# A change to a kernel

A Trainium2 kernel in raw Bass. Each change is traced through the code before it is run; then its result is given, and at the end why.

## The inputs

From the reference program:

~~~python
D_MODEL = 1024
BATCH = 1
SEQ = 256
DEPTH = 2
DEC_BATCH = 1
DEC_SEQ = 32
PAST_LEN = 128
CHUNK = 64
Q_BLOCK = 128
HEAD_DIM = 64
ROPE_THETA = 10000.0
N_HEADS_A = 4
N_KV_A = 2
WINDOW_A = 128
N_HEADS_B = 4
N_IDX_HEADS = 4
IDX_DIM = 64
TOPK_MAX = 256
N_HEADS_C = 4
N_HEADS_D = 4
Q_LORA = 256
KV_LORA = 128
NOPE_DIM = 64
ROPE_DIM = 32
V_DIM_D = 64
D_MIX = (N_HEADS_A + N_HEADS_B + N_HEADS_C) * HEAD_DIM + N_HEADS_D * V_DIM_D
D_FF = 2816
DN_ALPHA = (2 * DEPTH) ** 0.25
DN_BETA = (8 * DEPTH) ** -0.25
LN_EPS = 1e-5
RMS_EPS = 1e-6
IN_SPLITS = (
    N_HEADS_A * HEAD_DIM, N_KV_A * HEAD_DIM, N_KV_A * HEAD_DIM,
    N_HEADS_B * HEAD_DIM, HEAD_DIM, HEAD_DIM,
    N_IDX_HEADS * IDX_DIM, IDX_DIM, N_IDX_HEADS,
    N_HEADS_C * HEAD_DIM, N_HEADS_C * HEAD_DIM, N_HEADS_C * HEAD_DIM,
    Q_LORA, KV_LORA, ROPE_DIM,
)
D_IN = sum(IN_SPLITS)
kernel_name = 'hybrid_streaming_encoder_step'
_drawn_inputs = setup_inputs
def setup_inputs(seed: int = 0) -> dict:
    key = jax.random.key(seed)
    ks = jax.random.split(key, 24)
    def nrm(k, shape, scale):
        return jax.random.normal(k, shape, jnp.float32) * scale
    win = min(WINDOW_A, PAST_LEN)
    return {
        'x_prompt': nrm(ks[0], (BATCH, SEQ, D_MODEL), 1.0),
        'x_sample': nrm(ks[1], (DEC_BATCH, DEC_SEQ, D_MODEL), 1.0),
        'cache_a_k': nrm(ks[2], (DEPTH, DEC_BATCH, win, N_KV_A, HEAD_DIM), 1.0),
        'cache_a_v': nrm(ks[3], (DEPTH, DEC_BATCH, win, N_KV_A, HEAD_DIM), 1.0),
        'cache_b_k': nrm(ks[4], (DEPTH, DEC_BATCH, PAST_LEN, HEAD_DIM), 1.0),
        'cache_b_v': nrm(ks[5], (DEPTH, DEC_BATCH, PAST_LEN, HEAD_DIM), 1.0),
        'cache_b_kidx': nrm(ks[6], (DEPTH, DEC_BATCH, PAST_LEN, IDX_DIM), 1.0),
        'cache_c_k': nrm(ks[7], (DEPTH, DEC_BATCH, PAST_LEN, N_HEADS_C, HEAD_DIM), 1.0),
        'cache_c_v': nrm(ks[8], (DEPTH, DEC_BATCH, PAST_LEN, N_HEADS_C, HEAD_DIM), 1.0),
        'cache_d_ckv': nrm(ks[9], (DEPTH, DEC_BATCH, PAST_LEN, KV_LORA), 1.0),
        'cache_d_krope': nrm(ks[10], (DEPTH, DEC_BATCH, PAST_LEN, ROPE_DIM), 1.0),
        'ln_g': 1.0 + nrm(ks[11], (DEPTH, 3, D_MODEL), 0.02),
        'ln_b': nrm(ks[12], (DEPTH, 3, D_MODEL), 0.02),
        'ffn_gate': nrm(ks[13], (DEPTH, 2, D_MODEL, D_FF), D_MODEL ** -0.5),
        'ffn_up': nrm(ks[14], (DEPTH, 2, D_MODEL, D_FF), D_MODEL ** -0.5),
        'ffn_down': nrm(ks[15], (DEPTH, 2, D_FF, D_MODEL), DN_BETA * D_FF ** -0.5),
        'w_in': nrm(ks[16], (DEPTH, D_MODEL, D_IN), D_MODEL ** -0.5),
        'attn_sinks': nrm(ks[17], (DEPTH, N_HEADS_A), 0.5),
        'g_cq': 1.0 + nrm(ks[18], (DEPTH, Q_LORA), 0.02),
        'g_ckv': 1.0 + nrm(ks[19], (DEPTH, KV_LORA), 0.02),
        'w_uq': nrm(ks[20], (DEPTH, Q_LORA, N_HEADS_D * (NOPE_DIM + ROPE_DIM)), Q_LORA ** -0.5),
        'w_ukv': nrm(ks[21], (DEPTH, KV_LORA, N_HEADS_D * (NOPE_DIM + V_DIM_D)), KV_LORA ** -0.5),
        'w_o': nrm(ks[22], (DEPTH, D_MIX, D_MODEL), DN_BETA * D_MIX ** -0.5),
    }
def setup_inputs(seed=0):
    import zlib
    import numpy as np
    out = dict(_drawn_inputs(seed))
    spreads = {}
    factors = {'cache_c_k': 4.801,
     'cache_d_krope': 3.36,
     'attn_sinks': 54.134,
     'g_cq': 8.0,
     'g_ckv': 2.867}
    for name, (base, spread) in spreads.items():
        noise = np.random.default_rng([zlib.crc32(name.encode()), seed]).standard_normal(out[name].shape)
        drawn = base * np.exp(spread * noise) if base else spread * noise
        out[name] = __import__('jax').numpy.asarray(drawn.astype(out[name].dtype))
    for name, factor in factors.items():
        out[name] = (out[name] * factor).astype(out[name].dtype)
    return out
~~~

## The kernel

This version passes the check below. Parts that the changes do not touch are left out, as marked.

~~~python
from contextlib import ExitStack
import concourse.bass as bass
from concourse import mybir
ALU = mybir.AluOpType
ACT = mybir.ActivationFunctionType
F32 = mybir.dt.float32
F32R = mybir.dt.float32r
BF16 = mybir.dt.bfloat16
AX_X = mybir.AxisListType.X
P = 128
DEPTH = 2
D_MODEL, D_FF = 1024, 2816
SEQ, DEC, PAST = 256, 32, 128
TOK = SEQ + DEC
KEYS = TOK + PAST
SKEYS = PAST + DEC
KD = D_MODEL // P
KF = D_FF // P
HD = 64
Q_LORA, KV_LORA, ROPE_D = 256, 128, 32
# ... lines 21 to 23 left out
DN_ALPHA = (2 * DEPTH) ** 0.25
LN_EPS, RMS_EPS = 1e-5, 1e-6
HIDE = -1e30
TAKEN = -3e38
CH = 2048
GU_CHUNKS = KF
DOWN_SPLIT = (8, 8, 6)
DOWN_CHUNKS = 4 * len(DOWN_SPLIT)
FFN_CHUNKS = GU_CHUNKS + DOWN_CHUNKS
TM_CHUNKS, FM_CHUNKS = 2, 9
MIX_CHUNKS = TM_CHUNKS + FM_CHUNKS + 1
WO_CHUNKS = 4
FFN0_AT, MIX_AT = 0, FFN_CHUNKS
WO_AT = MIX_AT + MIX_CHUNKS
FFN1_AT = WO_AT + WO_CHUNKS
LAYER_CHUNKS = FFN1_AT + FFN_CHUNKS
TM_AT = MIX_AT + 2
POOL_LOW = tuple(range(WO_AT, FFN1_AT))
NRAW, NSPLIT = 3, 3
TURN, ALONE = 6, 4
TURNS = (GU_CHUNKS - ALONE) // TURN
assert TURNS * TURN + ALONE == GU_CHUNKS and TURN % NRAW == 0 and TURN % NSPLIT == 0
EARLY = (0, 1, 2, 3, 4)
EARLY_FFN, EARLY_MIX = 2, 2
BY_DVE = 3
ZW = SEQ + DEC + 2
assert LAYER_CHUNKS % NRAW == 0 and LAYER_CHUNKS % NSPLIT == 0
def fm_local(i):
    return MIX_AT + i + (TM_CHUNKS if i >= 2 else 0)
def fm_chunk(local):
    return local - MIX_AT - (TM_CHUNKS if local >= TM_AT else 0)
def chunk_width(local):
    for at in (FFN0_AT, FFN1_AT):
        if at + GU_CHUNKS <= local < at + FFN_CHUNKS:
            return DOWN_SPLIT[(local - at - GU_CHUNKS) % 3] * 256
    if TM_AT <= local < TM_AT + TM_CHUNKS:
        return 4 * V_TOK
    if MIX_AT <= local < WO_AT - 1:
        return 8 * P * len(FM_TILES[fm_chunk(local)])
    if local == WO_AT - 1:
        return 2 * 3 * P + 512
    return CH
QI, QB, QA, QC = 0, 2, 4, 6
KI, KB, KA, CKV, KC, KR = 0, 1, 2, 3, 4, 6
FM_TILES = ((0, 1), (2, 3), (4, 5), (6, 7), (8, 9), (10, 11), (12,), (13,), (14,))
TILES, PAIRS = 15, 6
T_QI, T_KK, T_KA, T_KC, T_QC, T_QA, T_CQ, T_CKV, T_QB = 0, 2, 3, 4, 6, 8, 10, 12, 13
ROPES = ((T_QI, QI), (T_KK, None), (T_QA, QA), (T_QB, QB))
ROPED = 5
# ... lines 73 to 84 left out
def encoder_program(nc, weights, x_in, ln_gb, rms_g, sinks, k_cache, v_cache, tables, mats, masks, kr_tables,
                    out_y, out_k, out_ka, out_v, out_vs, out_va):
    ctx = ExitStack()
    with ctx:
# ... lines 89 to 102 left out
        hT, _ = sb("hT", [P, KD, TOK])
# ... lines 104 to 114 left out
        gb, _ = sb("gb", [P, DEPTH, 3, 2, KD])
        rg, _ = sb("rg", [P, DEPTH, 3])
        snk, _ = sb("snk", [P, DEPTH, 9])
# ... lines 118 to 124 left out
        rstd, _ = sb("rstd", [P, TOK])
# ... lines 126 to 135 left out
        minus_mean, e = sb("minus_mean", [P, TOK], offset=e)
# ... lines 137 to 166 left out
        ps = ctx.enter_context(nc.psum_tensor("ps", [P, 8, 512], F32))
# ... lines 168 to 179 left out
        def sem(name):
            return ctx.enter_context(nc.semaphore(name))
# ... lines 182 to 188 left out
        zeros_ready = sem("zeros_ready")
        first_high, first_low = sem("first_high"), sem("first_low")
        second_high, second_low = sem("second_high"), sem("second_low")
        high_ready = sem("high_ready")
        low_ready = sem("low_ready")
        chunk_used = sem("chunk_used")
        x_high_ready, x_low_ready = sem("x_high_ready"), sem("x_low_ready")
        h_ready = sem("h_ready")
        silu_ready, gated_ready = sem("silu_ready"), sem("gated_ready")
        hid_high_ready, hid_low_ready = sem("hid_high_ready"), sem("hid_low_ready")
        tile6_ready = sem("tile6_ready")
        z_ready = sem("z_ready")
        zsq_ready = sem("zsq_ready")
        zsq_added = sem("zsq_added")
        zsum_ready, zsqsum_ready = sem("zsum_ready"), sem("zsqsum_ready")
        all_squares_ready = sem("all_squares_ready")
        mean_ready, stat_ready = sem("mean_ready"), sem("stat_ready")
        zx_high_ready, zx_low_ready = sem("zx_high_ready"), sem("zx_low_ready")
        mean_copied = sem("mean_copied")
        columns_ready, half_low_ready = sem("columns_ready"), sem("half_low_ready")
        early_read, early_scaled = sem("early_read"), sem("early_scaled")
# ... lines 210 to 216 stand in the diff
        swapped, swap_read = sem("swapped"), sem("swap_read")
        rows_turned = [sem(f"rows_turned{parity}") for parity in range(2)]
        roped = sem("roped")
        squares_merged = sem("squares_merged")
        latent_squared, latent_summed = sem("latent_squared"), sem("latent_summed")
        latent_rstd_ready, latent_ready = sem("latent_rstd_ready"), sem("latent_ready")
        latent_high_ready, latent_low_ready = sem("latent_high_ready"), sem("latent_low_ready")
        d_projected = sem("d_projected")
        d_copied = sem("d_copied")
        logits_ready, relu_ready, scored = sem("logits_ready"), sem("relu_ready"), sem("scored")
        topk_done = sem("topk_done")
        scores_ready, max_ready, sink_ready = sem("scores_ready"), sem("max_ready"), sem("sink_ready")
        exp1_ready, exp_ready, probs_ready = sem("exp1_ready"), sem("exp_ready"), sem("probs_ready")
        transposed = sem("transposed")
        t_copied_act, t_copied_dve = sem("t_copied_act"), sem("t_copied_dve")
        c_scores_ready, c_log_ready = sem("c_scores_ready"), sem("c_log_ready")
        softplus_ready = sem("softplus_ready")
        c_high_ready, c_low_ready = sem("c_high_ready"), sem("c_low_ready")
        kr_roped, kr_projected, kr_copied, k_shared = sem("kr_roped"), sem("kr_projected"), sem("kr_copied"), sem("k_shared")
        c_sum_ready, c_weights_ready = sem("c_sum_ready"), sem("c_weights_ready")
        weighted_ready = sem("weighted_ready")
        o_high_ready, o_low_ready = sem("o_high_ready"), sem("o_low_ready")
        part_ready, part_added = sem("part_ready"), sem("part_added")
        wo_ready = sem("wo_ready")
        act_link, dve_link, pe_link, pool_link = sem("act_link"), sem("dve_link"), sem("pe_link"), sem("pool_link")
        def ge(eng, semaphore, value):
            if value > 0:
                eng.wait_ge(semaphore, value)
        def first_part(chunk0, pair):
            return chunk0[:, 4 * P * pair:4 * P * pair + 4 * P]
        def gate_bank(t):
            return 2 if t == 3 else (0, 6, 4)[t % 3]
        def down_bank(q):
            return (6, 4)[q % 2]
        def turned(r):
            return cq_x[:, :, :] if r == 1 else relu_l[:, 0:2 * TOK].rearrange("p (j t) -> p j t", j=2)
        def turned_count(l, r):
            return 4 * 16 * (2 * l + r // 2 + 1)
        def last_bank(j):
            return (0, 1, 6, 7, 4)[j - BY_DVE]
        def sums_whole(n):
            return n in EARLY and n % 3 != 1
        def whole_before(n):
            return sum(sums_whole(m) for m in range(n))
        def squares_added(n, q):
            return 2 * n + q
        def stat_banks(n):
            return ps[:, 2, 0:TOK], ps[:, 3, 0:TOK]
        def next_chunks(n):
            return (n // 3 + (n % 3 == 2)) * LAYER_CHUNKS + (MIX_AT, FFN1_AT, FFN0_AT)[n % 3]
        def early_before(n):
            return EARLY.index(n)
        def by_pool(c):
            return c % LAYER_CHUNKS in POOL_LOW and c > 1
        def landed(c):
            return 16 * (c // NRAW + (c % NRAW > 0))
        def hidden(tensor, t, m):
            if isinstance(m, int):
                return tensor[:, t, :]
            return tensor[:, bass.ds(TURN * m + t, 1), :].rearrange("p o n -> p (o n)")
        def c_parts(h):
            return c_z[:, h, 0:256], c_z[:, h, 288:416], c_z[:, h, 256:288], c_z[0:32, h, 416:448]
        def o_halves(name):
            k = 2 * WO_ROW[name]
            return (oc_high[:, :, :], oc_low[:, :, :]) if name == "C" else (x_high[:, k:k + 2, :], x_low[:, k:k + 2, :])
# ... lines 282 to 286 left out
        def _(sp):
            def load(l, local, m):
# ... lines 289 to 292 left out
                if c >= NRAW:
                    sp.wait_ge(low_ready, TURN * m + (c - NRAW + 1))
                if local in (TM_AT + NRAW, TM_AT + NRAW + 1):
                    sp.wait_ge(v_parts_ready, l + 1)
                sp.dma_start(raw[:, local % NRAW, 0:n], src).then_inc(raw_landed[c % NRAW], 16)
            def turn_rows(l, r):
                sp.wait_ge(proj_copied, TILES * l + ROPES[r][0] + 2)
                if r == 2:
                    sp.wait_ge(scored, 3 * l + 1)
                if r == 3:
                    sp.wait_ge(roped, ROPED * l + 3)
                for b in range(4):
                    other = b + 1 - 2 * (b % 2)
                    sp.dma_start(turned(r)[32 * b:32 * b + 32], rope_x[32 * other:32 * other + 32, r % 2, :, :])\
                        .then_inc(rows_turned[r % 2], 16)
            for pair in range(4):
                sp.dma_start(first_part(raw[:, 0, :], pair), first_part(weights[0, 0], pair)).then_inc(first_landed[pair], 16)
                sp.dma_start(hT[:, 2 * pair:2 * pair + 2, :], x_in[:, 2 * pair:2 * pair + 2, :]).then_inc(x_landed[pair], 16)
            for pair in range(4):
                sp.dma_start(first_part(raw[:, 1, :], pair), first_part(weights[0, 1], pair))\
                    .then_inc(second_landed[pair] if pair < 3 else raw_landed[1], 16)
            for l in range(DEPTH):
                local = 2 * int(l == 0)
                while local < LAYER_CHUNKS:
                    if local in (FFN0_AT + ALONE, FFN1_AT + ALONE):
                        with sp.Fori(0, TURNS) as m:
                            for u in range(TURN):
                                load(l, local + u, m)
                        local += TURNS * TURN
                    else:
                        if local == TM_AT + NRAW:
                            turn_rows(l, 0)
                            turn_rows(l, 1)
                        if local == WO_AT:
                            turn_rows(l, 2)
                        if local == WO_AT + 3:
                            turn_rows(l, 3)
# ... lines 330 to 336 stand in the diff
        def _(pool):
            pool.wait_ge(raw_landed[1], 16)
            for dst, src in ((tab, tables), (mat, mats), (gb, ln_gb), (rg, rms_g), (snk, sinks), (kr_tab, kr_tables)):
                pool.dma_start(dst[:], src).then_inc(const_landed, 16)
            pool.dma_start(msk[:, 0:1024], masks[:, 0:1024]).then_inc(const_landed, 16)
            pool.dma_start(rep_bf[:, :], masks[0:32, 1024:1152]).then_inc(const_landed, 16)
            links = [0]
            def link(ins):
                links[0] += 1
                ins.then_inc(pool_link, 1)
                pool.wait_ge(pool_link, links[0])
            def square_sums(n):
                for q in (1, 2):
                    pool.wait_ge(zsq_ready, 5 * n + q + 1)
                    pool.tensor_tensor(zsqsum[:, :, :], zsqsum[:, :, :], zsq[:, :, :], ALU.add).then_inc(zsq_added, 1)
                    pool.wait_ge(zsq_added, squares_added(n, q))
                link(pool.tensor_tensor(zsqsum[:, 0, :], zsqsum[:, 0, :], zsqsum[:, 1, :], ALU.add))
                pool.wait_ge(zsq_ready, 5 * n + 4)
                pool.tensor_tensor(zsqsum[:, 0, :], zsqsum[:, 0, :], zsq[:, 0, :], ALU.add).then_inc(zsqsum_ready, 1)
            def low(l, local):
                c = l * LAYER_CHUNKS + local
# ... lines 358 to 360 left out
                for i in range(4):
                    n = slice(512 * i, 512 * i + 512)
                    ins = pool.tensor_tensor(wl[:, n], r[:, n], wh[:, n].bitcast(F32), ALU.subtract)
                ins.then_inc(low_ready, 1)
            for l in range(DEPTH):
# ... lines 366 to 391 left out
        def _(pe):
# ... lines 393 to 397 left out
            def three(out, wh, wl, xh, xl, first, last):
                pe.matmul(out, wh, xh, start=first, stop=False, skip_group_check=True)
                pe.matmul(out, wh, xl, start=False, stop=False, skip_group_check=True)
                return pe.matmul(out, wl, xh, start=False, stop=last, skip_group_check=True)
# ... lines 402 to 477 left out
            def stats(n):
                if n == 0:
                    pe.wait_ge(const_landed, 8 * 16)
                first = (0 if n not in EARLY else EARLY_MIX if n % 3 == 1 else EARLY_FFN)
                for k in range(first):
                    early_tile(n, k)
                mean, square = stat_banks(n)
                pe.wait_ge(zsum_ready, n + 1)
                if sums_whole(n):
                    pe.matmul(mean, ones, zsum[:, 0, :], start=True, stop=True).then_inc(mean_ready, 1)
                    pe.wait_ge(all_squares_ready, whole_before(n) + 1)
                    pe.matmul(square, ones, zsqsum[:, 0, :], start=True, stop=True).then_inc(stat_ready, 1)
                    for k in range(first, KD):
# ... lines 491 to 497 left out
                pe.matmul(mean, ones, z[:, 7, :], start=False, stop=True, skip_group_check=True).then_inc(mean_ready, 1)
# ... lines 499 to 503 left out
                if n in EARLY:
                    for k in range(first, KD):
                        early_tile(n, k)
            def center_last():
                for j in range(BY_DVE, KD):
                    out = ps[:, last_bank(j), 0:TOK]
                    pe.matmul(out, ident, z[:, j, :], start=True, stop=False, skip_group_check=True)
                    if j == BY_DVE:
                        pe.wait_ge(mean_copied, len(EARLY) + 1)
                    pe.matmul(out, ident, minus_mean[:, :], start=False, stop=True, skip_group_check=True)\
                        .then_inc(last_centered, 1)
# ... lines 515 to 564 left out
            def masked(parts):
                for out, m in parts:
                    first = [P, 2] + list(m.shape[1:])
                    m = m.rearrange("p (o k) -> p o k", o=1) if len(m.shape) == 2 else \
                        m.rearrange("p (o c) k -> p o c k", o=1)
                    yield out, m.to_broadcast(first)
# ... lines 571 to 594 left out
            def scores_d():
# ... lines 596 to 621 left out
                for pairs, last in ((nope, False), (turned, True)):
                    for lo, hi, keys in ((256, 384, slice(TOK, KEYS)), (384, 416, slice(SEQ, TOK))):
                        for (i, g), (q, k) in zip(slots, pairs):
                            rows = 32 * (2 * g + i)
                            mm = pe.matmul(ps[rows:rows + 32, b0, lo:hi], q[:, SEQ:TOK], k[:, keys],
                                           start=False, stop=last, skip_group_check=True)
                mm.then_inc(scores_ready, 1)
            def bcast(m, n):
                return m.rearrange("p (o k) -> p o k", o=1).to_broadcast([P, n, m.shape[-1]])
# ... lines 631 to 748 left out
            def mixer(l):
# ... lines 750 to 781 left out
                def sample_tokens():
                    pe.wait_ge(h_ready, KD * event)
                    for k in range(KD):
                        w = chunk(TM_AT + k // 4)[0].rearrange("p (k n) -> p k n", k=4)[:, k % 4, :]
                        rows = slice(32 * (k % 4), 32 * (k % 4) + 32)
                        mm = pe.matmul(ps[rows, TM_BANK[2], 0:V_TOK], hT[:, k, SEQ:TOK], w, start=(k < 4), stop=(k >= 4),
# ... lines 788 to 849 left out
                def d_queries(j, bank):
                    for k in range(2):
                        last = three(ps[:, bank, 0:TOK], uqh[:, k, j * P:(j + 1) * P], uql[:, k, j * P:(j + 1) * P],
                                     cq_high[:, k, :], cq_low[:, k, :], k == 0, k == 1)
                    return last
                def d_values(bank):
                    for half in range(2):
# ... lines 857 to 861 left out
                        last = pe.matmul(out, xh, ukl[:, 256:512], start=False, stop=True, skip_group_check=True)
                    return last
# ... lines 864 to 913 left out
            for l in range(DEPTH):
# ... lines 915 to 922 left out
        def _(act):
# ... lines 924 to 929 left out
            def high_until(n):
                while split[0] < min(n, DEPTH * LAYER_CHUNKS):
# ... lines 932 to 939 left out
            def ffn(l, i):
# ... lines 941 to 957 left out
                for t in range(ALONE):
                    if f > 0 and t == 0:
                        act.wait_ge(early_scaled, early_before(3 * l + 2 * i - 1) + 1)
                        act.activation(silu_g[:, 0, :], silu_g[:, 0, :], ACT.Silu, bias=shift[:, 0, 1:2]).then_inc(silu_ready, 1)
# ... lines 962 to 974 left out
            def early_high(n, j):
                if n in EARLY:
                    act.activation(zx_high[:, j, 0:TOK], z[:, j, :], ACT.Copy,
                                   scale=gb[:, n // 3, n % 3, 0, j:j + 1]).then_inc(zx_high_ready, 1)
            def early_columns(n):
                return act.activation(zx_high[:, :, TOK:ZW].rearrange("p k c -> p c k"), gb[:, n // 3, n % 3, :, :], ACT.Copy)
            def square(n, q):
# ... lines 982 to 986 left out
                elif q == 0:
# ... lines 988 to 990 left out
                    if n in EARLY:
# ... lines 992 to 1008 left out
                            high_until(next_chunks(n) + NSPLIT)
                        return
                    act.activation(zsq[:, :, :], z[:, 2 * q:2 * q + 2, :], ACT.Square).then_inc(zsq_ready, 1)
                    early_high(n, 2 * q)
                    early_high(n, 2 * q + 1)
            def norm(n):
                l, which = n // 3, n % 3
                act.wait_ge(mean_ready, n + 1)
                act.activation(msq[:, :], stat_banks(n)[0], ACT.Square, scale=1.0 / D_MODEL).then_inc(msq_ready, 1)
                act.activation(minus_mean[:, :], stat_banks(n)[0], ACT.Copy, scale=-1.0 / D_MODEL).then_inc(mean_copied, 1)
                if n in EARLY:
                    high_until(next_chunks(n) + NSPLIT)
                act.wait_ge(var_ready, n + 1)
                link(act.activation(rstd[:, :], var[:, :], ACT.Ln))
                act.activation(rstd[:, :], rstd[:, :], ACT.Exp, scale=-0.5).then_inc(rstd_ready, 1)
                if n < 3 * DEPTH - 1:
                    for j in range(1, KD):
                        act.wait_ge(norm_ready, KD * n + j + 1)
                        act.activation(x_high[:, j, :], z[:, j, :], ACT.Identity,
                                       bias=gb[:, l, which, 1, j:j + 1]).then_inc(x_high_ready, 1)
                        if which > 0 and j == 4:
                            act.preload_act_table_set("silu_and_others")
# ... lines 1031 to 1036 stand in the diff
                                   bias=gb[:, l, which, 1, j:j + 1]).then_inc(h_ready, 1)
                if n in EARLY and which > 0:
                    high_until(next_chunks(n) + NSPLIT + 2)
            def softmax(l, s, scale):
                b1, b0 = SCORES_AT[s], SCORES_AT[s] + 2
                pr, neg, total = prob[:, s % 2, :], neg_m[:, s % 2, :], sums[:, s % 2, :]
                act.wait_ge(max_ready, 2 * (3 * l + s) + 1)
                for h in range(4):
                    ins = act.activation(pr[:, 512 + 256 * h:768 + 256 * h], ps[:, b1 + h // 2, 256 * (h % 2):256 * (h % 2) + 256],
                                         ACT.Exp, bias=neg[:, h:h + 1], scale=scale, accum_out=total[:, h:h + 1])
                ins.then_inc(exp1_ready, 1)
                act.wait_ge(max_ready, 2 * (3 * l + s + 1))
                for h in range(4):
                    act.activation(pr[:, 128 * h:128 * h + 128], ps[:, b0 + h // 2, 128 * (h % 2):128 * (h % 2) + 128],
                                   ACT.Exp, bias=neg[:, 4 + h:5 + h], scale=scale, accum_out=total[:, 4 + h:5 + h])
                if s == 0:
                    act.wait_ge(sink_ready, l + 1)
                    act.activation(sink_e[:, :], top_s[:, :], ACT.Exp)
                act.activation(pr[:, 1536:1696], ps[:, b0, 256:416], ACT.Exp, bias=neg[:, 8:9], scale=scale,
                               accum_out=total[:, 8:9]).then_inc(exp_ready, 1)
            def copy_t(l, s):
                for g in ((0, 1, 2) if s == 0 else (0, 2)):
# ... lines 1059 to 1066 left out
            def mixer(l):
# ... lines 1068 to 1074 left out
                def copy(dst, t, scale=1.0):
                    finished(t)
                    act.activation(dst, ps[:, tile_bank(t), 0:TOK], ACT.Copy, scale=scale).then_inc(proj_copied, 1)
# ... lines 1078 to 1084 left out
                def latent_rstd(r):
                    act.wait_ge(latent_summed, 2 * l + r + 1)
                    out = (msq, var)[r]
                    link(act.activation(out[:, :], ps[:, r, 0:TOK], ACT.Ln, bias=eps[:, :],
                                        scale=1.0 / (Q_LORA, KV_LORA)[r]))
                    act.activation(out[:, :], out[:, :], ACT.Exp, scale=-0.5).then_inc(latent_rstd_ready, 1)
                z4 = ps[:, 2:6, 0:448]
                act.wait_ge(h_ready, KD * (3 * l + 1))
                act.wait_ge(early_scaled, early_before(3 * l) + 1)
                for j in range(2):
                    act.activation(rope_x[:, 0, j, :], silu_g[:, j, :], ACT.Identity,
                                   bias=shift[:, j, 1:2]).then_inc(proj_copied, 1)
# ... lines 1097 to 1129 left out
                link(act.activation(c_z[:, :, :], c_z[:, :, :], ACT.Exp, scale=-1.0))
                act.activation(c_z[:, :, :], c_z[:, :, :], ACT.Ln, bias=1.0).then_inc(c_log_ready, 1)
# ... lines 1132 to 1191 left out
            for pair in range(4):
# ... lines 1193 to 1196 left out
                for j in (2 * pair, 2 * pair + 1):
                    act.activation(x_high[:, j, :], hT[:, j, :], ACT.Copy).then_inc(x_high_ready, 1)
# ... lines 1199 to 1202 left out
            for l in range(DEPTH):
# ... lines 1204 to 1210 left out
        def _(dve):
# ... lines 1212 to 1217 left out
            def low_until(n):
                while split[0] < min(n, DEPTH * LAYER_CHUNKS):
# ... lines 1220 to 1231 left out
            def low_half(c, half, signal=None):
                if c >= DEPTH * LAYER_CHUNKS:
# ... lines 1234 to 1240 left out
                ins = dve.tensor_tensor(wl, r, wh.bitcast(F32), ALU.subtract)
# ... lines 1242 to 1246 left out
            def ffn(l, i):
# ... lines 1248 to 1252 left out
                def gate(t, m=0):
# ... lines 1254 to 1260 left out
                    dve.scalar_tensor_tensor(out=gated[:, t % 2, :], in0=silu_g[:, t % 2, :], scalar=0.5,
                                             in1=ps[:, gate_bank(t) + 1, 0:TOK], op0=ALU.mult, op1=ALU.mult)\
# ... lines 1263 to 1265 left out
                def early_gate():
# ... lines 1267 to 1270 left out
                    for g, out in ((0, silu_g[:, 0, :]), (1, gated[:, 0, :])):
                        ins = dve.scalar_tensor_tensor(out=out, in0=minus_mean[:, :], scalar=shift[:, g, 0:1],
                                                       in1=ps[:, gate_bank(0) + g, 0:TOK], op0=ALU.mult, op1=ALU.add)
                    ins.then_inc(early_read, 1)
                    dve.wait_ge(early_read, early_before(n) + 1)
                    dve.tensor_tensor(silu_g[:, 0, :], silu_g[:, 0, :], rstd[:, :], ALU.mult).then_inc(early_scaled, 1)
                    dve.tensor_scalar(shift[:, 1, 1:2], shift[:, 1, 1:2], 0.5, None, ALU.mult)
                    link(dve.scalar_tensor_tensor(out=gated[:, 0, :], in0=gated[:, 0, :], scalar=0.5, in1=rstd[:, :],
                                                  op0=ALU.mult, op1=ALU.mult))
                    low_until(base + 2 + NSPLIT)
                    dve.wait_ge(silu_ready, f * KF + 1)
                    dve.scalar_tensor_tensor(out=gated[:, 0, :], in0=gated[:, 0, :], scalar=shift[:, 1, 1:2],
                                             in1=silu_g[:, 0, :], op0=ALU.add, op1=ALU.mult).then_inc(gated_ready, 1)
# ... lines 1284 to 1300 left out
            def residual(n, q, used, after):
                ge(dve, h_ready, KD * n)
# ... lines 1303 to 1308 left out
                for tiles in ((2 * q, 2),) if q < 3 else ((6, 1), (7, 1)):
                    at_, count = tiles
# ... lines 1311 to 1314 left out
                    zt, out = z[:, at_:at_ + count, :], ps[:, bank + at_ % 2:bank + at_ % 2 + count, 0:TOK]
                    if n % 3 == 1:
                        dve.tensor_tensor(zt, zt, out, ALU.add).then_inc(z_ready, 1)
                    else:
                        dve.scalar_tensor_tensor(out=zt, in0=hT[:, at_:at_ + count, :], scalar=DN_ALPHA,
                                                 in1=out, op0=ALU.mult, op1=ALU.add).then_inc(z_ready, 1)
                    if at_ == 6:
                        dve.wait_ge(z_ready, 5 * n + 4)
                        ins = dve.tensor_tensor(zsum[:, 0, :], zsum[:, 0, :], z[:, 6, :], ALU.add)
# ... lines 1324 to 1327 left out
                    if at_ == 7 and sums_whole(n):
                        dve.wait_ge(z_ready, 5 * (n + 1))
                        dve.tensor_tensor(zsum[:, 0, :], zsum[:, 0, :], z[:, 7, :], ALU.add).then_inc(zsum_ready, 1)
                        dve.wait_ge(zsqsum_ready, n + 1)
                        dve.wait_ge(zsq_ready, 5 * (n + 1))
                        dve.tensor_tensor(zsqsum[:, 0, :], zsqsum[:, 0, :], zsq[:, 1, :], ALU.add)\
# ... lines 1334 to 1346 left out
                link(dve.tensor_tensor(zsum[:, :, :], z[:, 0:2, :] if q == 1 else zsum[:, :, :], zq, ALU.add))
                if q == 2:
                    link(dve.tensor_tensor(zsum[:, 0, :], zsum[:, 0, :], zsum[:, 1, :], ALU.add))
                if n % 3 != 1:
                    early_low(n, q)
            def early_columns(n):
                dve.tensor_tensor(zx_low[:, :, TOK:ZW].rearrange("p k c -> p c k"), gb[:, n // 3, n % 3, :, :],
                                  zx_high[:, :, TOK:ZW].rearrange("p k c -> p c k").bitcast(F32), ALU.subtract)
            def early_low(n, q):
                if n not in EARLY:
                    return
                l, which = n // 3, n % 3
                if n == q == 0:
                    dve.wait_ge(const_landed, 8 * 16)
                if q == 0 and which != 1:
                    dve.wait_ge(zx_high_ready, KD * early_before(n) + 1)
                    early_columns(n)
                for j in (2 * q, 2 * q + 1):
                    dve.wait_ge(zx_high_ready, KD * early_before(n) + j + 1)
                    dve.scalar_tensor_tensor(out=zx_low[:, j, 0:TOK], in0=z[:, j, :], scalar=gb[:, l, which, 0, j:j + 1],
                                             in1=zx_high[:, j, 0:TOK].bitcast(F32), op0=ALU.mult,
                                             op1=ALU.subtract).then_inc(zx_low_ready, 1)
            def norm(n):
                l, which = n // 3, n % 3
# ... lines 1371 to 1392 stand in the diff
                                             op1=ALU.subtract).then_inc(x_low_ready, 1)
                dve.wait_ge(msq_ready, n + 1)
                dve.wait_ge(stat_ready, n + 1)
                link(dve.scalar_tensor_tensor(out=var[:, :], in0=stat_banks(n)[1], scalar=1.0 / D_MODEL, in1=msq[:, :],
# ... lines 1397 to 1402 stand in the diff
                    low_half(next_chunks(n) + 2, 0, half_low_ready)
# ... lines 1404 to 1415 stand in the diff
                    center(j)
                    if j > 2:
                        low(j - 2)
                    scale(j)
                    if n in EARLY and j == (3 if which == 0 else 4):
# ... lines 1421 to 1426 stand in the diff
                link(ins)
                dve.wait_ge(values_copied, 3 * (l + 1))
                x = v_tok[:, :, V_R:V_TOK].rearrange("p b (h n) -> p b h n", h=2)
                cos, sin = kr_tab[:, 0, :, :], kr_tab[:, 1, :, :]
                for h in range(2):
                    dve.tensor_tensor(kr_a[:, :, h, :], x[:, :, h, :], cos, ALU.mult)
                for h in range(2):
                    ins = dve.tensor_tensor(kr_b[:, :, h, :], x[:, :, 1 - h, :], sin, ALU.mult)
                link(ins)
                dve.tensor_tensor(kr_t[:, :, 0, :], kr_a[:, :, 0, :], kr_b[:, :, 0, :], ALU.subtract)
                dve.tensor_tensor(kr_t[:, :, 1, :], kr_a[:, :, 1, :], kr_b[:, :, 1, :], ALU.add).then_inc(kr_roped, 1)
            def rope_cos(r):
                return qn[:, :, :] if r == 1 else rope_a[:, :, :]
            def rope_first(l, r):
                dve.wait_ge(proj_copied, TILES * l + ROPES[r][0] + 2)
                link(dve.tensor_tensor(rope_cos(r), rope_x[:, r % 2, :, :],
                                       tab[:, 0, 1:2, :].to_broadcast([P, 2, TOK]), ALU.mult))
            def rope_rest(l, r):
                dve.wait_ge(rows_turned[r % 2], turned_count(l, r))
                link(dve.tensor_tensor(rope_b[:, :, :], turned(r),
                                       tab[:, 1, 1:2, :].to_broadcast([P, 2, TOK]), ALU.mult))
# ... lines 1448 to 1450 left out
                if tile is None:
                    cos = rope_cos(r)
                    dve.tensor_tensor(kT[0:64, KI, 0:TOK], cos[0:64, 0, :], rope_b[0:64, 0, :], ALU.add)
                    dve.tensor_tensor(kT[64:128, KB, 0:TOK], cos[64:128, 0, :], rope_b[64:128, 0, :], ALU.add)
                    ins = dve.tensor_tensor(kT[:, KA, 0:TOK], cos[:, 1, :], rope_b[:, 1, :], ALU.add)
                else:
                    if r >= 2:
                        for g in range(2):
                            rows = slice(64 * g, 64 * g + 64)
                            dve.tensor_tensor(qs[rows, r - 2, 64 * g:64 * g + 64].rearrange("p (i t) -> p i t", i=2),
                                              rope_a[rows, :, SEQ:TOK], rope_b[rows, :, SEQ:TOK], ALU.add)
                    ins = dve.tensor_tensor(qT[:, tile:tile + 2, :], rope_a[:, :, :], rope_b[:, :, :], ALU.add)
                ins.then_inc(roped, 1)
                dve.wait_ge(roped, ROPED * l + r + 1)
            def rope_d(l):
                dve.wait_ge(d_copied, 4 * l + 2)
                link(dve.tensor_tensor(rope_a[:, 0, :], rope_x[:, 0, 0, :], tab[:, 0, 0, :], ALU.mult))
                dve.wait_ge(swapped, l + 1)
                dve.tensor_tensor(rope_b[:, 0, :], ps[:, D_SWAP, 0:TOK], tab[:, 1, 0, :], ALU.mult).then_inc(swap_read, 1)
                dve.wait_ge(swap_read, l + 1)
                dve.tensor_tensor(qd_rot[:, :], rope_a[:, 0, :], rope_b[:, 0, :], ALU.add).then_inc(roped, 1)
            s_blk1, s_rest = score[:, 0:256], score[:, 256:416]
            s_blk0, s_smp = s_rest[64:128, 0:128], s_rest[0:32, :]
            def weigh(l, out, mask, relu, h, b, rows):
                w = v_tok[rows, b, W_I + h:W_I + h + 1]
                if h == 0 and mask is None:
                    link(dve.tensor_scalar(out, relu, w, None, ALU.mult))
                else:
                    link(dve.scalar_tensor_tensor(out=out, in0=relu, scalar=w, in1=mask if h == 0 else out,
                                                  op0=ALU.mult, op1=ALU.add))
# ... lines 1481 to 1500 left out
            def choose(first, last):
                for s in top_rounds[first:last]:
# ... lines 1503 to 1505 left out
                if last == len(top_rounds):
                    for rows, a, s in ((slice(0, P), slice(128, 384), s_blk1), (slice(64, P), slice(0, 128), s_blk0),
                                       (slice(0, 32), slice(384, 544), s_smp)):
                        link(dve.tensor_scalar(hide_b[rows, a], s, TAKEN, HIDE, ALU.not_equal, ALU.mult))
                    dve.sem_inc(topk_done, 1)
            def largest(l, s, scale):
                b1, b0 = SCORES_AT[s], SCORES_AT[s] + 2
                sk, neg = snk[:, l, :], neg_m[:, s % 2, :]
                def bound(cols):
                    if s == 0:
                        link(dve.scalar_tensor_tensor(out=top_s[:, cols], in0=top_s[:, cols], scalar=scale, in1=sk[:, cols],
                                                      op0=ALU.mult, op1=ALU.max))
                        return dve.tensor_scalar(neg[:, cols], top_s[:, cols], -1.0, None, ALU.mult)
                    return dve.tensor_scalar(neg[:, cols], top_s[:, cols], -scale, None, ALU.mult)
# ... lines 1520 to 1526 left out
                if s == 0:
                    dve.wait_ge(max_ready, 2 * (3 * l + s + 1))
                    dve.tensor_tensor(top_s[:, :], sk, neg, ALU.add).then_inc(sink_ready, 1)
            def divide(l, s):
                dve.wait_ge(exp_ready, 3 * l + s + 1)
                if s == 0:
                    link(dve.tensor_tensor(sums[:, 0, :], sums[:, 0, :], sink_e[:, :], ALU.add))
                link(dve.reciprocal(recip[:, :], sums[:, s % 2, :]))
                pr = prob[:, s % 2, :]
                for a, n in ((0, 128), (512, 256)):
                    v = pr[:, a:a + 4 * n].rearrange("p (h k) -> p h k", h=4)
                    r = recip[:, 4 * (a == 0):4 * (a == 0) + 4].rearrange("p (h o) -> p h o", o=1).to_broadcast([P, 4, n])
                    dve.tensor_tensor(v, v, r, ALU.mult)
                dve.tensor_scalar(pr[:, 1536:1696], pr[:, 1536:1696], recip[:, 8:9], None, ALU.mult).then_inc(probs_ready, 1)
# ... lines 1541 to 1557 left out
            def early_queries(l):
# ... lines 1559 to 1561 left out
                for j in range(2):
                    ins = dve.scalar_tensor_tensor(out=silu_g[:, j, :], in0=minus_mean[:, :], scalar=shift[:, j, 0:1],
                                                   in1=ps[:, gate_bank(0) + j, 0:TOK], op0=ALU.mult, op1=ALU.add)
                ins.then_inc(early_read, 1)
                dve.wait_ge(early_read, early_before(n) + 1)
                dve.tensor_tensor(silu_g[:, :, :], silu_g[:, :, :],
                                  rstd[:, :].rearrange("p (o t) -> p o t", o=1).to_broadcast([P, 2, TOK]),
                                  ALU.mult).then_inc(early_scaled, 1)
            def mixer(l):
# ... lines 1571 to 1596 left out
                for half in range(2):
                    heads = slice(2 * half, 2 * half + 2)
                    dve.scalar_tensor_tensor(out=c_z[:, heads, :], in0=ps[:, 2 + 2 * half:4 + 2 * half, 0:448], scalar=0.0,
                                             in1=c_z[:, heads, :], op0=ALU.max, op1=ALU.add).then_inc(softplus_ready, 1)
# ... lines 1601 to 1607 left out
                dve.tensor_tensor(cq_sq[:, 0, :], cq_sq[:, 0, :], cq_sq[:, 1, :], ALU.add).then_inc(squares_merged, 1)
# ... lines 1609 to 1619 left out
                for j in range(2):
                    ins = dve.scalar_tensor_tensor(out=cq_x[:, j, :], in0=cq_x[:, j, :], scalar=rg[:, l, j:j + 1],
                                                   in1=msq[:, :], op0=ALU.mult, op1=ALU.mult)
# ... lines 1623 to 1633 left out
                dve.scalar_tensor_tensor(out=kT[:, CKV, 0:TOK], in0=kT[:, CKV, 0:TOK], scalar=rg[:, l, 2:3],
                                         in1=var[:, :], op0=ALU.mult, op1=ALU.mult).then_inc(latent_ready, 1)
# ... lines 1636 to 1668 left out
            def part(l, q):
# ... lines 1670 to 1675 left out
                dve.scalar_tensor_tensor(out=z[:, 2 * q:2 * q + 2, :], in0=hT[:, 2 * q:2 * q + 2, :], scalar=DN_ALPHA,
                                         in1=ps[:, bank:bank + 2, 0:TOK], op0=ALU.mult, op1=ALU.add)\
# ... lines 1678 to 1682 left out
            for j in range(KD):
# ... lines 1684 to 1693 left out
                dve.tensor_tensor(x_low[:, j, :], hT[:, j, :], x_high[:, j, :].bitcast(F32),
# ... lines 1695 to 1703 left out
            for l in range(DEPTH):
# ... lines 1705 to 1710 left out
def _pack_weights(ins, np):
    w = np.zeros((DEPTH, LAYER_CHUNKS, P, CH), np.float32)
# ... lines 1713 to 1726 left out
    for l in range(DEPTH):
# ... lines 1728 to 1755 left out
def _constants(np, bf16):
# ... lines 1757 to 1761 left out
    for which, half in ((0, 16), (1, 32)):
# ... lines 1763 to 1766 left out
        tab[:, 0, which] = np.cos(ang)
        tab[:, 1, which] = sign * np.sin(ang)
        mats[p, which, np.where(p % (2 * half) < half, p + half, p - half)] = 1.0
# ... lines 1770 to 1791 left out
def kernel(**inputs):
# ... lines 1793 to 1800 left out
    gb = np.stack([ins["ln_g"], ins["ln_b"]], 2).reshape(DEPTH, 3, 2, KD, P).transpose(4, 0, 1, 2, 3)
    rg = np.concatenate([ins["g_cq"], ins["g_ckv"]], 1).reshape(DEPTH, 3, P).transpose(2, 0, 1)
    sink = ins["attn_sinks"]
    sinks = np.concatenate([np.broadcast_to(sink, (P, DEPTH, 4)), np.broadcast_to(sink, (P, DEPTH, 4)),
                            np.repeat(sink, 32, axis=1).T[:, :, None]], 2)
    bk, bi, kr = (ins[n][:, 0].transpose(0, 2, 1) for n in ("cache_b_k", "cache_b_kidx", "cache_d_krope"))
    ka = ins["cache_a_k"][:, 0].reshape(DEPTH, PAST, 128).transpose(0, 2, 1)
    kc = ins["cache_c_k"][:, 0].reshape(DEPTH, PAST, 256).transpose(0, 2, 1)
    k_cache = np.stack([np.tile(bi, (1, 2, 1)), np.tile(bk, (1, 2, 1)), ka, ins["cache_d_ckv"][:, 0].transpose(0, 2, 1),
                        kc[:, 0:128], kc[:, 128:256], np.tile(kr, (1, 4, 1))], 2)
    v_cache = np.concatenate([ins["cache_a_v"][:, 0].reshape(DEPTH, PAST, 128), ins["cache_b_v"][:, 0],
                              ins["cache_c_v"][:, 0].reshape(DEPTH, PAST, 256)], 2)
    arrays = {"weights": _pack_weights(ins, np), "x_in": x, "ln_gb": gb, "rms_g": rg, "sinks": sinks,
              "k_cache": k_cache, "v_cache": v_cache, "tables": tab, "mats": mats, "masks": masks, "kr_tables": kr_tab}
    arrays = {k: np.ascontiguousarray(v) for k, v in arrays.items()}
    outs = {"out_y": (P, KD, TOK), "out_k": (DEPTH, P, 7, TOK), "out_ka": (DEPTH, P, 96),
            "out_v": (DEPTH, P, 2, 448), "out_vs": (DEPTH, 32, 448), "out_va": (DEPTH, 96, 128)}
# ... lines 1818 to 1822 left out
    y = r["out_y"].transpose(1, 0, 2).reshape(D_MODEL, TOK).T
    k = r["out_k"].transpose(0, 3, 2, 1)
    v = np.concatenate([r["out_v"].transpose(0, 2, 1, 3).reshape(DEPTH, SEQ, 448), r["out_vs"]], 1)
    ka_s = np.concatenate([r["out_ka"].transpose(0, 2, 1), k[:, SEQ:, KA]], 1)
    va_s = np.concatenate([r["out_va"], v[:, SEQ:, 0:128]], 1)
    def states(s, a_k, a_v):
        n = s.stop - s.start
        kc_ = k[:, s, KC:KC + 2].reshape(DEPTH, 1, n, 4, 64)
        return (a_k.reshape(DEPTH, 1, 128, 2, 64), a_v.reshape(DEPTH, 1, 128, 2, 64), k[:, None, s, KB, 64:128],
                v[:, None, s, V_B:V_B + 64], k[:, None, s, KI, 0:64], kc_,
                v[:, None, s, V_C:V_C + 256].reshape(DEPTH, 1, n, 4, 64), k[:, None, s, CKV], k[:, None, s, KR, 64:96])
# ... lines 1834 to 1836 left out
~~~

## The check

Each version is built for the chip and then run in the instruction-level simulator with its race detector on. The run must end, and the outputs must be finite and agree with the reference within bounds. A version can fail by a data race, a semaphore race, a deadlock, NaN or inf, wrong values, a read of memory that it has not written, or a refusal by the build. The simulator fills memory that was never written with NaN and refuses most reads of bytes that still belong to an earlier tile.

## Change 1, to the kernel above

~~~diff
--- before.py
+++ after.py
@@ -210,7 +210,7 @@
         msq_ready, var_ready = sem("msq_ready"), sem("var_ready")
         rstd_ready = sem("rstd_ready")
         centered, norm_ready = sem("centered"), sem("norm_ready")
-        last_centered = sem("last_centered")
+        last_centered, last_row_ready = sem("last_centered"), sem("last_row_ready")
         values_copied = sem("values_copied")
         v_parts_ready, v_parts_copied, v_added = sem("v_parts_ready"), sem("v_parts_copied"), sem("v_added")
         half_ready, proj_copied = sem("half_ready"), sem("proj_copied")
@@ -330,7 +330,9 @@
                         load(l, local, 0)
                         local += 1
             for pair in range(4):
-                sp.wait_ge(h_ready, KD * (3 * DEPTH - 1) + 2 * pair + 2)
+                sp.wait_ge(h_ready, KD * (3 * DEPTH - 1) + min(2 * pair + 2, KD - 1))
+                if pair == 3:
+                    sp.wait_ge(last_row_ready, 1)
                 sp.dma_start(out_y[:, 2 * pair:2 * pair + 2, :], hT[:, 2 * pair:2 * pair + 2, :]).then_inc(y_stored, 16)
             sp.wait_ge(y_stored, 4 * 16)
         @block.gpsimd
@@ -1031,6 +1033,12 @@
                         if j == (3 if which == 0 else 6):
                             high_until(next_chunks(n) + NSPLIT + 1)
                     high_until(next_chunks(n) + NSPLIT + (n in EARLY))
+                if n == 3 * DEPTH - 1:
+                    for j in range(KD - 1):
+                        act.wait_ge(norm_ready, KD * n + j + 1)
+                        act.activation(hT[:, j, :], z[:, j, :], ACT.Identity, bias=gb[:, l, which, 1, j:j + 1],
+                                       scale=gb[:, l, which, 0, j:j + 1]).then_inc(h_ready, 1)
+                    return
                 for j in range(KD):
                     act.wait_ge(norm_ready, KD * n + j + 1)
                     act.activation(hT[:, j, :], z[:, j, :], ACT.Identity,
@@ -1371,22 +1379,13 @@
                 def center(j):
                     dve.tensor_tensor(z[:, j, :], minus_mean[:, :], z[:, j, :], ALU.add).then_inc(centered, 1)
                 def scale(j):
-                    if n in EARLY or j < BY_DVE:
-                        dve.wait_ge(centered, KD * n + j + 1)
-                        x = z[:, j, :]
-                    else:
-                        dve.wait_ge(last_centered, j - BY_DVE + 1)
-                        x = ps[:, last_bank(j), 0:TOK]
-                    dve.scalar_tensor_tensor(out=z[:, j, :], in0=x, scalar=gb[:, l, which, 0, j:j + 1],
+                    dve.wait_ge(centered, KD * n + j + 1)
+                    dve.scalar_tensor_tensor(out=z[:, j, :], in0=z[:, j, :], scalar=gb[:, l, which, 0, j:j + 1],
                                              in1=rstd[:, :], op0=ALU.mult, op1=ALU.mult).then_inc(norm_ready, 1)
                 def high_first():
-                    if n == 3 * DEPTH - 1:
-                        return
                     dve.wait_ge(norm_ready, KD * n + 1)
                     dve.tensor_scalar(x_high[:, 0, :], z[:, 0, :], gb[:, l, which, 1, 0:1], None, ALU.add)                       .then_inc(x_high_ready, 1)
                 def low(j):
-                    if n == 3 * DEPTH - 1:
-                        return
                     dve.wait_ge(x_high_ready, KD * (n + 1) + j + 1)
                     dve.scalar_tensor_tensor(out=x_low[:, j, :], in0=z[:, j, :], scalar=gb[:, l, which, 1, j:j + 1],
                                              in1=x_high[:, j, :].bitcast(F32), op0=ALU.add,
@@ -1397,6 +1396,9 @@
                                               op0=ALU.mult, op1=ALU.subtract))
                 dve.tensor_scalar(var[:, :], var[:, :], 0.0, LN_EPS, ALU.max, ALU.add).then_inc(var_ready, 1)
                 dve.wait_ge(mean_copied, n + 1)
+                if n == 3 * DEPTH - 1:
+                    last_rows(n)
+                    return
                 center(0)
                 center(1)
                 if n in EARLY:
@@ -1404,12 +1406,6 @@
                 dve.wait_ge(rstd_ready, n + 1)
                 scale(0)
                 high_first()
-                if n not in EARLY:
-                    for j in range(2, BY_DVE):
-                        center(j)
-                    for j in range(1, KD):
-                        scale(j)
-                    return
                 low(0)
                 scale(1)
                 for j in range(2, KD):
@@ -1421,6 +1417,25 @@
                         low_half(next_chunks(n) + 2, 1)
                 low(KD - 2)
                 low(KD - 1)
+            def last_rows(n):
+                def over_rows(m, count):
+                    return m[:, :].rearrange("p (o t) -> p o t", o=1).to_broadcast([P, count, TOK])
+                dve.tensor_tensor(z[:, 0:BY_DVE, :], over_rows(minus_mean, BY_DVE), z[:, 0:BY_DVE, :],
+                                  ALU.add).then_inc(centered, 1)
+                dve.wait_ge(rstd_ready, n + 1)
+                for first, count in ((0, 1), (1, 2), (3, 2), (5, 2), (7, 1)):
+                    if first < BY_DVE:
+                        dve.wait_ge(centered, KD * n + 1)
+                        x = z[:, first:first + count, :]
+                    else:
+                        dve.wait_ge(last_centered, first - BY_DVE + count)
+                        x = ps[:, last_bank(first):last_bank(first) + count, 0:TOK]
+                    dve.tensor_tensor(z[:, first:first + count, :], x, over_rows(rstd, count), ALU.mult)\
+                       .then_inc(norm_ready, count)
+                dve.wait_ge(norm_ready, KD * (n + 1))
+                l, which = n // 3, n % 3
+                dve.tensor_scalar(hT[:, KD - 1, :], z[:, KD - 1, :], gb[:, l, which, 0, KD - 1:KD],
+                                  gb[:, l, which, 1, KD - 1:KD], ALU.mult, ALU.add).then_inc(last_row_ready, 1)
             def key_rotation(l):
                 for rows in (slice(32, 64), slice(64, 128)):
                     ins = dve.memset(v_tok[rows, 2, V_R:V_TOK], 0.0)
~~~

### Trace

1. Inventory, in diff order.
 - A semaphore `last_row_ready` is added.
 - The output loop on `sp` waits for `h_ready` at a capped value, and pair 3 also waits for `last_row_ready`.
 - ACT's `norm` gets a branch for n = 5. It writes `hT` rows 0 to 6 with scale and bias, then returns.
 - DVE's `scale`/`high_first`/`low` lose their cases for n = 5.
 - DVE's `norm` calls `last_rows(n)` and returns after the `mean_copied` wait, and the old non-EARLY block goes.
 - `last_rows` touches `z`, `minus_mean`, `rstd`, `gb`, PSUM banks 0, 1, 6, 7, 4, `hT` row 7, and `centered`, `rstd_ready`, `last_centered`, `norm_ready`, `last_row_ready`.

2. Which n takes which path? `EARLY = (0, 1, 2, 3, 4)` and `3 * DEPTH - 1` is 5, so only n = 5 is outside EARLY. In `scale`, the removed else branch served only n = 5 with j >= 3. The removed returns in `high_first` and `low` served n = 5, which now returns before either call. Norms 0 to 4 keep their instructions.

3. Output waits. KD is 8, so `KD * 5` is 40. The four pairs wait for 40 + min(2, 7) = 42, 44, 46 and 40 + min(8, 7) = 47. ACT adds one per row for `range(7)`, giving 41 to 47. Pair 0 needs rows 0 and 1, which is 42. Pair 2 needs rows 4 and 5, which is 46. Pair 3 reads rows 6 and 7: row 6 is increment 47, and row 7 comes from DVE under `last_row_ready` = 1. `last_row_ready` has a single increment, on the instruction writing row 7. Both reads are covered, and no printed wait asks `h_ready` for 48.

4. `centered` counts. Norms 0 to 4 each centre eight rows, so the value entering n = 5 is 40. The joint instruction over rows 0 to 2 adds one, to 41. The waits for first = 0 and first = 1 both ask for `KD * n + 1` = 41, which that instruction alone supplies when it completes. This matters because the Trainium skill's VectorE page says program order does not make a same-engine read-after-write safe; the semaphore does here.

5. Could the centring overwrite rows still being read? The statistics and squares read `z` before `stat_ready`. DVE has waited for `stat_ready` n + 1 and `mean_copied` n + 1 before calling `last_rows`. PE's `center_last` reads only `z[:, j, :]` for j from 3, so rows 0 to 2 are not its operands. Moving row 2's centring ahead of `rstd_ready` gives no new reader. `minus_mean` is only read by both engines.

6. Banks by hand. `last_bank` is (0, 1, 6, 7, 4) for j = 3..7.
 - first 3, count 2: slice 0:2, rows 3 and 4, wait for `last_centered` 3 - 3 + 2 = 2.
 - first 5, count 2: slice 6:8, rows 5 and 6, wait for 4.
 - first 7, count 1: slice 4:5, row 7, wait for 5.
 PE increments `last_centered` once per row in the order 3, 4, 5, 6, 7, on the second matmul, so value 2 means banks 0 and 1 are finished. The grouping is consecutive in both rows and banks.

7. Bank collisions? While DVE reads banks 0 and 1, PE may write 6, 7 and then 4. While DVE reads 6 and 7, PE may write 4. These are distinct banks, and PE goes back to none of them inside `center_last`. ACT's read of bank 2 preceded `mean_copied`. After that point ACT works on SBUF only: `var`, `rstd`, `z`, `hT`. No pair shares a bank.

8. Does overwriting `z` rows 3 and 4 race with PE's reads? Each row's first matmul reads `z[:, j, :]`, and the increment sits on the later matmul. The TensorE page states that matmuls complete in program order, so value 2 covers both reads. The same holds for 4 and 5.

9. `norm_ready` values. It enters at 40 and receives 1, 2, 2, 2, 1, giving 41, 43, 45, 47, 48. ACT waits for 41 to 47. Row 0 goes at 41. Row 1 asks for 42 and is released at 43, when rows 1 and 2 are both written. Row 3 asks for 44 and is released at 45; row 5 asks for 46 and row 6 for 47, both released at 47. All increments come from one in-order queue, so no wait can be met by an unrelated one. DVE never rewrites a row once announced.

10. Is an increment of 2 on a compute instruction legal? The skill's overview says compute semaphores increment by 1, next to the rule of 16 for DMA. `.then_inc(norm_ready, count)` passes 2 three times. The printed code uses only 1 on compute instructions, so nothing here shows 2 being accepted. `then_inc` does take a value, and the DMA form passes 16 through the same argument. The skill does not describe a refusal of other compute values. This stays open as the main risk; arithmetically the scheme is sound.

11. Operand shapes. `over_rows` turns [P, 288] into [P, 1, 288] and broadcasts to [P, count, 288]. This is the form `early_queries` uses on `rstd`. Input, output and broadcast are [P, 3, 288], [P, 2, 288] or [P, 1, 288] in agreement. Each PSUM case has one tensor input from PSUM and one from SBUF, within the one-PSUM-input limit. Two-bank reads of 288 columns already occur in `part`. All operands start at partition 0, so no quadrant mismatch arises.

12. Arithmetic. `z` for n = 5 becomes centred times `rstd`, without gamma. ACT computes `scale * in + bias` with `gb[..., 0, j]` and `gb[..., 1, j]`, both [P, 1]. DVE's row 7 uses gamma with `ALU.mult`, then beta with `ALU.add`. That is the layer norm once, with no gamma doubled or missing. The two pointer scalars are from one tensor and share a dtype.

13. Row 7 of `hT`. The last printed readers are DVE's `residual(5, 3)` for `at_ == 7`, whose result fed the statistics already waited for, and DVE's `part` and mixer matmuls long before. ACT's earlier write of row 7 at n = 4 is behind `ge(dve, h_ready, KD * n)` with 40. The read of `z` row 7 is behind `dve.wait_ge(norm_ready, KD * (n + 1))`, that is 48, reached exactly. ACT never writes row 7 in this norm, so the split has no double writer.

14. Deadlock check. DVE posts `var_ready` before `last_rows`. ACT then makes `rstd` and posts `rstd_ready` without needing DVE. PE needs only `mean_copied`, from ACT. DVE's self-wait for 48 follows all five increments. `last_rows` is defined in the same block, so the closure finds it when `norm` runs. The call order of `center_last` and the block endings are left out of the print.

15. Weighing. No race, missing count or numeric fault was found. The riskiest new access is the paired PSUM read at banks 0:2 with its increment of 2. It is closed by `dve.wait_ge(last_centered, first - BY_DVE + count)` for the data, while acceptance of the value 2 is unproven. The forecast is a pass, with a build refusal as the chief alternative.

Verdict before the run: it passes the check (chance of passing: 82 in 100).

### Result

The version passed the check. It also gave the right result on a Trainium2 chip.

## Why change 1 passed

A near version failed with a data race:

~~~text
PsumBankConflict: PSUM bank conflict (core 0): Activation READ(ps) and the earlier DVE READ(ps) both use PSUM bank 2, partitions 0-31, and nothing orders them: the earlier instruction is DVE instruction #903 and engine Activation is only synchronized with DVE instructions through #902.
[cut]
~~~

From that version to this one:

~~~diff
--- before.py
+++ after.py
@@ -46,5 +46,5 @@
 EARLY = (0, 1, 2, 3, 4)
 EARLY_FFN, EARLY_MIX = 2, 2
-BY_DVE = 4
+BY_DVE = 3
 ZW = SEQ + DEC + 2
 assert LAYER_CHUNKS % NRAW == 0 and LAYER_CHUNKS % NSPLIT == 0
@@ -254,5 +254,5 @@
             return 4 * 16 * (2 * l + r // 2 + 1)
         def last_bank(j):
-            return (0, 1, 6, 7)[j - BY_DVE]
+            return (0, 1, 6, 7, 4)[j - BY_DVE]
         def sums_whole(n):
             return n in EARLY and n % 3 != 1
@@ -1391,9 +1391,4 @@
                                              in1=x_high[:, j, :].bitcast(F32), op0=ALU.add,
                                              op1=ALU.subtract).then_inc(x_low_ready, 1)
-                last = n == 3 * DEPTH - 1
-                if last:
-                    dve.wait_ge(mean_ready, n + 1)
-                    dve.scalar_tensor_tensor(out=z[:, 0, :], in0=stat_banks(n)[0], scalar=-1.0 / D_MODEL, in1=z[:, 0, :],
-                                             op0=ALU.mult, op1=ALU.add).then_inc(centered, 1)
                 dve.wait_ge(msq_ready, n + 1)
                 dve.wait_ge(stat_ready, n + 1)
@@ -1402,5 +1397,5 @@
                 dve.tensor_scalar(var[:, :], var[:, :], 0.0, LN_EPS, ALU.max, ALU.add).then_inc(var_ready, 1)
                 dve.wait_ge(mean_copied, n + 1)
-                if last:
+                if n == 3 * DEPTH - 1:
                     last_rows(n)
                     return
@@ -1426,10 +1421,10 @@
                 def over_rows(m, count):
                     return m[:, :].rearrange("p (o t) -> p o t", o=1).to_broadcast([P, count, TOK])
-                dve.tensor_tensor(z[:, 1:BY_DVE, :], over_rows(minus_mean, BY_DVE - 1), z[:, 1:BY_DVE, :],
+                dve.tensor_tensor(z[:, 0:BY_DVE, :], over_rows(minus_mean, BY_DVE), z[:, 0:BY_DVE, :],
                                   ALU.add).then_inc(centered, 1)
                 dve.wait_ge(rstd_ready, n + 1)
-                for first, count in ((0, 1), (1, 2), (3, 1), (4, 2), (6, 2)):
+                for first, count in ((0, 1), (1, 2), (3, 2), (5, 2), (7, 1)):
                     if first < BY_DVE:
-                        dve.wait_ge(centered, KD * n + 1 + (first > 0))
+                        dve.wait_ge(centered, KD * n + 1)
                         x = z[:, first:first + count, :]
                     else:
~~~

The weak place is PSUM bank 2, where `stat_banks(n)` puts the mean sum. In `norm`, ACT reads it twice after `mean_ready`: for `msq`, then for `minus_mean`. The near version made DVE wait for the same `mean_ready` and read `stat_banks(n)[0]` into `z[:, 0, :]`. Both engines were thereby ordered after PE, but not with each other. The message names an Activation read and DVE read #903 of bank 2. It does not quote the source, but #903 is likely that `scalar_tensor_tensor`.

In this version DVE does not read bank 2 in `norm` at all. It reads `stat_banks(n)[1]`, bank 3, after `msq_ready` and `stat_ready`. It then waits at `dve.wait_ge(mean_copied, n + 1)` and centres rows 0 to 2 from `minus_mean` in SBUF, which ACT's second bank 2 read produced. Rows 3 to 7 come from banks 0, 1, 6, 7 and 4, each group behind `last_centered` at 2, 4 and 5.

The deciding rule is the PSUM page's: two engines must not use one bank and quadrant at once, read against read included. The message enforces the same rule. That the near version would collide on a chip is likely, not run.

The trace in hindsight. Step 7 decides: it sets DVE's reads of banks 0, 1, 6 and 7 against PE's writes, places ACT's bank 2 read before `mean_copied`, and finds that "No pair shares a bank". It did not say outright that DVE reads bank 3 and never bank 2 in `norm`. Steps 4, 6 and 9 recount correctly: 41 for the joint centring; 2, 4, 5 for `last_centered`; 41, 43, 45, 47, 48 for `norm_ready`. Step 10's doubt is settled: increments of 2 on DVE instructions built, passed and gave the right result on the chip, although the overview page says compute semaphores go by 1. Step 14 left the call order of `center_last` open because those lines are not printed; the simulator's pass shows no deadlock there.

To carry over. When a change moves a PSUM read to another engine or earlier, list every engine that reads that bank and find a wait between each pair. A shared wait on the producer does not order two readers, and the PSUM page counts two engines reading one bank and quadrant at once as a collision.
